# A change to a kernel

A Trainium2 kernel in Tile. Each change is traced through the code before it is run; then its result is given, and at the end why.

## The inputs

From the reference program:

~~~python
D_MODEL = 1024
BATCH = 1
SEQ = 256
DEPTH = 2
N_MIXERS = 2
N_SSM_LAYERS = (DEPTH + 1) // 2
N_ATTN_LAYERS = DEPTH // 2
SSM_WIDTH = D_MODEL
SSM_GROUP = 16
SSM_GROUPS = SSM_WIDTH // SSM_GROUP
SSM_STATE = 64
DT_MIN = 1e-3
DT_MAX = 1e-1
HEAD_DIM = 128
N_HEADS = D_MODEL // HEAD_DIM
ATTN_WIDTH = N_HEADS * HEAD_DIM
ROT_DIM = HEAD_DIM // 4
ROPE_THETA = 500000.0
MOBA_BLOCK = 256
MOBA_TOPK = 3
Q_CHUNK = 128
NORM_EPS = 1e-6
MLA_HEADS = 8
MLA_NOPE = 64
MLA_ROPE = 32
MLA_V = 64
MLA_Q_RANK = 256
MLA_KV_RANK = 128
Q_BLOCK = 128
CONV_CH = 512
CONV_WIDTH = 31
RET_HEADS = 4
RET_DK = 128
RET_DV = 256
RET_CHUNK = 128
FFN_HIDDEN = -(-8 * D_MODEL // (3 * 256)) * 256
N_BRANCH = 3
ROPE_BASE = 10000.0
EPS = 1e-6
IN_SPLITS = (MLA_Q_RANK, MLA_KV_RANK, MLA_ROPE, 2 * CONV_CH,
             RET_HEADS * RET_DK, RET_HEADS * RET_DK, RET_HEADS * RET_DV, RET_HEADS * RET_DV,
             N_BRANCH * D_MODEL)
_drawn_inputs = setup_inputs
def setup_inputs(seed=0):
    out = dict(first_inputs(seed))
    for name, value in second_inputs(seed + 1).items():
        if name != "x":
            out[name + "_2"] = value
    return out
def setup_inputs(seed=0):
    import zlib
    import numpy as np
    out = dict(_drawn_inputs(seed))
    spreads = {}
    factors = {'norm_g': 3.538,
     'ssm_a_re': 43.493,
     'ssm_b_glu': 8.0,
     'attn_q_gain': 8.0,
     'attn_k_gain': 8.0,
     'ln_ffn_post_2': 16.783,
     'mla_q_norm_2': 21.819,
     'mla_kv_norm_2': 8.0,
     'conv_ln_g_2': 22.512,
     'conv_ln_b_2': 23.856,
     'ret_gn_g_2': 27.552,
     'ln_mix_post_2': 8.0,
     'ln_ffn_pre_2': 3.658,
     'conv_b_dw_2': 8.0,
     'ret_decay_logits_2': 29.72}
    for name, (base, spread) in spreads.items():
        noise = np.random.default_rng([zlib.crc32(name.encode()), seed]).standard_normal(out[name].shape)
        drawn = base * np.exp(spread * noise) if base else spread * noise
        out[name] = __import__('jax').numpy.asarray(drawn.astype(out[name].dtype))
    for name, factor in factors.items():
        out[name] = (out[name] * factor).astype(out[name].dtype)
    return out
~~~

## The kernel

This version passes the check below. Parts that the changes do not touch are left out, as marked.

~~~python
from contextlib import ExitStack
from collections import deque
import itertools
import math
import numpy as np
import concourse.bass as bass
import concourse.tile as tile
from concourse import mybir
F32 = mybir.dt.float32
F32R = mybir.dt.float32r
I32 = mybir.dt.int32
AF = mybir.ActivationFunctionType
ALU = mybir.AluOpType
AX = mybir.AxisListType
PSUM = bass.MemoryType.PSUM
DRAM = bass.MemoryType.DRAM
EPS = 1e-6
TAPS = 3
AHEAD = 4
EARLY = 3
ORDER = "k1 z1 q0 k0 v0 z0 q1 v1".split()
RATES = [1, 1, 1, 1, 1, 1, 2, 2]
C = 512
KT = 2
TWO_PI_HI, TWO_PI_MID, TWO_PI_LO = 6.28125, 0.0019350051879882812, 3.019916050561733e-07
MAGIC = 12582912.0
def col_layout():
    off, n = {}, 0
    for name, w in (("norm_g", 16), ("mix_pre", 16), ("ffn_pre", 16), ("mcg", 6),
                    ("dw", 248), ("dwb", 8), ("cln_g", 8), ("cln_b", 8), ("b_glu", 8), ("d", 8)):
        off[name] = n
        n += w
    return off, n
def row_layout():
    off, n = {}, 0
    for name, w in (("q_gain", 128), ("k_gain", 128), ("decay", 16), ("inv_m", 16), ("inv_r", 64)):
        off[name] = n
        n += w
    return off, n
COL, NCOL = col_layout()
ROW, NROW = row_layout()
class Net:
    def __init__(self, ctx, tc, I):
        self.tc, self.nc, self.I = tc, tc.nc, I
        nc = self.nc
        pool = lambda name, bufs, **k: ctx.enter_context(tc.tile_pool(name=name, bufs=bufs, **k))
# ... lines 47 to 55 left out
        self.load_after = self.split_after = self.wi = None
        self.n = 0
    def stage(self, pages, temps, raws=0, halves=0):
        if getattr(self, "ctx0", None):
            self.ctx0.close()
        self.ctx0 = ExitStack()
        self.temps = temps
        self.wn, self.more = {}, {"raw": raws, "hi": halves, "lo": halves}
        self.bp = self.ctx0.enter_context(self.tc.tile_pool(name=self.nm("bp"), bufs=pages))
        self.sp = self.ctx0.enter_context(self.tc.tile_pool(name=self.nm("sp"), bufs=2))
    def xpage(self):
        return [self.xp.tile([128, 1024], F32, tag="x", name=self.nm("x")) for _ in range(2)]
    def nm(self, s):
        self.n += 1
        return f"{s}_{self.n}"
    def page(self, shape, name, dt=F32):
        assert int(np.prod(shape[1:])) <= 1024, shape
        return self.bp.tile(shape, dt, tag="q4", name=self.nm(name))
    def tmp(self, shape, tag, bufs=None, dt=F32):
        n = int(np.prod(shape[1:]))
        assert n <= 512, shape
        if n > 32:
            tag, bufs = "pg", self.temps
        elif n <= 8:
            tag, bufs = "t8", 32
        else:
            tag, bufs = "t32", 16
        return self.sp.tile(shape, dt, tag=tag, name=self.nm(tag), **({"bufs": bufs} if bufs else {}))
    def small(self):
        return self.sm.tile([128, C], F32, tag="sm", name=self.nm("sm"))
    def acc(self):
        return self.mm.tile([128, C], F32, tag="mm", name=self.nm("mm"))
    def pump(self):
        self.drain(self.soon)
        for _ in range(self.rate):
            if self.fill:
                self.fill.popleft()()
        for _ in range(self.rate2):
            if self.fill2:
                (self.fill2.popleft() or (lambda: None))()
    def drain(self, q):
        while q:
            q.popleft()()
# ... lines 99 to 112 left out
    def wbuf(self, tag):
        i = self.wn[tag] = self.wn.get(tag, -1) + 1
        more = self.more.get(tag, 0)
        pool, bufs = (self.wp, 4) if i % (4 + more) < 4 else (self.sp, more)
        return pool.tile([128, KT, C], F32 if tag == "raw" else F32R, tag=tag, name=self.nm(tag), bufs=bufs)
    def wtile(self, src, kn, nn, pre=True):
        if pre and self.pre:
            return self.pre.popleft()
        nc = self.nc
        raw, hi, lo = (self.wbuf(t) for t in ("raw", "hi", "lo"))
        r, h, l = raw[:, :kn, :nn], hi[:, :kn, :nn], lo[:, :kn, :nn]
        with self.tc.issue_after(self.load_after.ins) if self.load_after else ExitStack():
            nc.sync.dma_start(r, src.rearrange("(k p) n -> p k n", p=128))
        after = self.split_after
        if self.wi is not None:
            if self.wi >= EARLY:
                after = None, self.pn_split[1]
            self.wi += 1
            if self.wi == 12:
                self.wi = None
        with self.tc.issue_after(after[0].ins) if after and after[0] else ExitStack():
            nc.scalar.activation(h, r, AF.Copy)
        with self.tc.issue_after(after[1].ins) if after else ExitStack():
            self.last_lo = nc.vector.tensor_tensor(l, r, h.bitcast(F32), op=ALU.subtract)
        return hi, lo
    def mm3(self, out, xh, xl, wh, wl, first, last):
        nc = self.nc
        nc.tensor.matmul(out, xh, wh, start=first, stop=False)
        nc.tensor.matmul(out, xh, wl, start=False, stop=False)
        nc.tensor.matmul(out, xl, wh, start=False, stop=last)
    def gemm(self, xs, W, c0, ncols, evac, pts=None):
        KB = len(xs)
        pts = [self.acc(), self.acc()]
        for k0 in range(0, KB, KT):
# ... lines 147 to 157 left out
    def split(self, dh, dl, src, scale=None):
        nc = self.nc
        if scale is None:
            nc.scalar.activation(dh, src, AF.Copy)
            nc.vector.tensor_tensor(dl, src, dh.bitcast(F32), op=ALU.subtract)
        else:
            a = nc.scalar.activation(dh, src, AF.Copy if isinstance(scale, float) else AF.Identity, scale=scale)
            self.last_split = a, nc.vector.scalar_tensor_tensor(dl, src, scale, dh.bitcast(F32), op0=ALU.mult, op1=ALU.subtract)
    def transposed(self, t, row, pages, nb, gains=None, scale=None):
        nc = self.nc
        for b0 in range(0, nb, 4):
# ... lines 169 to 181 left out
    def pages(self, nb, name="xT"):
        return [(self.page([128, min(4, nb - b), 256], name + "h", F32R), self.page([128, min(4, nb - b), 256], name + "l", F32R))
                for b in range(0, nb, 4)]
    def blocks(self, pages):
        return [(h[:, b, :], l[:, b, :]) for h, l in pages for b in range(h.shape[1])]
# ... lines 187 to 205 left out
    def out_rows(self, xs, W, x, post, out=None):
        nc = self.nc
        KB = len(xs)
# ... lines 209 to 211 left out
        pts = [[self.acc(), self.acc()] for _ in range(2)]
        late = deque()
        def product(t, n, k0, kn, hi, lo):
            s = slice(t * 128, t * 128 + 128)
            for k in range(kn):
                xh, xl = xs[k0 + k]
                self.mm3(pts[t][n], xh[:, s], xl[:, s], hi[:, k, :], lo[:, k, :], k0 + k == 0, k0 + k == KB - 1)
        tiles = [(k0, n) for k0 in range(0, KB, KT) for n in range(2)]
        for i, (k0, n) in enumerate(tiles):
# ... lines 221 to 253 left out
    def rsqrt1(self, v):
        nc = self.nc
        ts, stt = nc.vector.tensor_scalar, nc.vector.scalar_tensor_tensor
        y, w, u, z, w2, r = (self.tmp([128, 1], "r1") for _ in range(6))
        ts(y.bitcast(I32), v.bitcast(I32), -0.5, 1597463007.0, op0=ALU.mult, op1=ALU.add)
        stt(w, y, v, y, op0=ALU.mult, op1=ALU.mult)
        stt(u, w, -10.0 / 3, w, op0=ALU.add, op1=ALU.mult)
        stt(z, u, 5.0, y, op0=ALU.add, op1=ALU.mult)
        stt(w2, z, v, z, op0=ALU.mult, op1=ALU.mult)
        stt(r, w2, -64.0 / 3, z, op0=ALU.add, op1=ALU.mult)
        return r
    def brow(self, src, n, tag):
        t = self.page([128, n], tag)
        self.nc.scalar.dma_start(t, src.to_broadcast([128, n]) if src.shape[0] == 1 else src)
        return t
    def consts(self):
        nc, I = self.nc, self.I
        first = self.cp.tile([128, 232], F32, name="first")
        nc.scalar.dma_start(first, I["c_first"])
        self.ident, self.g0, self.prm = first[:, :128], first[:, 128:136], first[:, 136:]
        self.col = self.cp.tile([128, NCOL], F32, name="colp")
        nc.scalar.dma_start(self.col, I["c_cols"])
    def consts2(self):
        nc, I = self.nc, self.I
        self.row = self.sp.tile([128, NROW], F32, tag="rowp", name="rowp", bufs=1)
        nc.scalar.dma_start(self.row, I["c_rows"].to_broadcast([128, NROW]))
        self.mask = self.sp.tile([128, 128], F32, tag="mask", name="mask", bufs=1)
        nc.scalar.dma_start(self.mask, I["c_mask"])
        self.rope1 = self.sp.tile([128, 2, 2, 16], F32, tag="rope1", name="rope1", bufs=1)
        nc.scalar.dma_start(self.rope1, I["c_rope1"])
    def colp(self, name, i, w):
        o = COL[name] + i * w
        return self.col[:, o:o + w]
    def rowp(self, name, w):
        o = ROW[name]
        return self.row[:, o:o + w]
    def sincos(self, out_c, out_s, ang, tag, after=None):
        nc = self.nc
        sh = list(ang.shape)
# ... lines 293 to 307 left out
    def tables2(self):
        nc, I = self.nc, self.I
        late = lambda: self.tc.issue_after(self.last_lo.ins)
        pos_i = self.sp.tile([128, 2], I32, tag="pos_i", name="pos_i", bufs=1)
        nc.scalar.dma_start(pos_i, I["positions_2"].rearrange("b (t p) -> p (b t)", p=128))
        pos = self.sp.tile([128, 2], F32, tag="pos", name="pos", bufs=1)
# ... lines 314 to 316 left out
        self.cs = self.sp.tile([128, 2, 2, 80], F32, tag="cs", name="cs", bufs=1)
# ... lines 318 to 338 left out
        self.lg = self.sp.tile([128, 16], F32, tag="lg", name="lg", bufs=1)
# ... lines 340 to 344 left out
        self.dist = self.sp.tile([128, 2, 2, 256], F32, tag="dist", name="dist", bufs=1)
# ... lines 346 to 350 left out
    def raw_tiles(self, W, c0, ncols, KB):
        return [W[k0 * 128:(k0 + KT) * 128, c0 + n0:c0 + n0 + C] for k0 in range(0, KB, KT) for n0 in range(0, ncols, C)]
    def load_raw(self):
        tag = ("raw", "hi", "lo")[self.raw_n % 3]
        self.raw_n += 1
        raw = self.wbuf(tag).bitcast(F32)
        self.nc.sync.dma_start(raw, self.todo.popleft().rearrange("(k p) n -> p k n", p=128))
        self.pre.append(raw)
    def gemm_raw(self, xs, ncols, evac, after=None):
        nc = self.nc
        pts = [self.acc() for _ in range(ncols // 256)]
        tiles = [(k0, n0) for k0 in range(0, len(xs), KT) for n0 in range(0, ncols, C)]
        def tile(k0, n0):
            def go(after=after):
                raw = self.pre.popleft()
                for b in range(4):
                    o = pts[n0 // 256 + b // 2][:, (b % 2) * 256:(b % 2) * 256 + 256]
                    for k in range(KT):
                        with self.tc.issue_after(after.ins) if after else ExitStack():
                            self.last_raw = nc.tensor.matmul(o, raw[:, k, b * 128:b * 128 + 128], xs[k0 + k], start=k0 + k == 0 and b % 2 == 0,
                                                             stop=k0 + k == len(xs) - 1, skip_group_check=True)
                if self.todo:
                    self.load_raw()
                self.pump()
                if (k0, n0) == tiles[-1]:
                    for b in range(ncols // 128):
                        evac(b, pts[b // 2][:, (b % 2) * 256:(b % 2) * 256 + 256])
            return go
        return [tile(*t) for t in tiles]
    def gemm_t(self, xs, W, c0, ncols, evac, order=None):
        KB = len(xs)
        nc = self.nc
        order = order or range(0, KB, KT)
        pts = [self.acc() for _ in range(ncols // 256)]
        for k0 in order:
            for n0 in range(0, ncols, C):
                hi, lo = self.wtile(W[k0 * 128:(k0 + KT) * 128, c0 + n0:c0 + n0 + C], KT, C)
                for b in range(4):
                    o = pts[n0 // 256 + b // 2][:, (b % 2) * 256:(b % 2) * 256 + 256]
                    for k in range(KT):
                        xh, xl = xs[k0 + k]
                        wh, wl = hi[:, k, b * 128:b * 128 + 128], lo[:, k, b * 128:b * 128 + 128]
                        first, last = k0 == order[0] and k == 0, k0 == order[-1] and k == KT - 1
                        nc.tensor.matmul(o, wh, xh, start=first and b % 2 == 0, stop=False, skip_group_check=True)
                        nc.tensor.matmul(o, wh, xl, start=False, stop=False, skip_group_check=True)
                        nc.tensor.matmul(o, wl, xh, start=False, stop=last, skip_group_check=True)
                self.pump()
        for b in range(ncols // 128):
            evac(b, pts[b // 2][:, (b % 2) * 256:(b % 2) * 256 + 256])
    def s5_params(self):
        nc = self.nc
# ... lines 402 to 404 left out
        mk = lambda n, k=1: self.sp.tile([128, k, 32], F32, tag="s5" + n, name="s5" + n, bufs=1)
# ... lines 406 to 426 left out
        pw = self.sp.tile([128, 3, 32, 5], F32, tag="s5pw", name="s5pw", bufs=1)
# ... lines 428 to 430 left out
        def neg(k, n):
            ts(pw[:, 0, :, k:k + n], pw[:, 2, :, k:k + n], -1.0, None, op0=ALU.mult)
        def times(out, a, n, re, im):
            sh = [128, 2, 32, n]
            m = [self.sp.tile(sh, F32, tag="s5m%d" % n, name=self.nm("s5m"), bufs=2) for _ in range(2)]
            tt(m[0], a[:, 1:3], re[:, None].to_broadcast(sh), op=ALU.mult)
            tt(m[1], a[:, 0:2], im[:, None].to_broadcast(sh), op=ALU.mult)
            tt(out, m[0], m[1], op=ALU.add)
        neg(1, 1)
        bc = lambda a, n: a.to_broadcast([128, 32, n])
        ts(nr, pw[:, 1, :, 1], -1.0, None, op0=ALU.add)
        for k, n in ((1, 1), (2, 2)):
            times(pw[:, 1:3, :, k + 1:k + 1 + n], pw[:, :, :, 1:1 + n], n, bc(pw[:, 1, :, k:k + 1], n), bc(pw[:, 2, :, k:k + 1], n))
            neg(k + 1, n)
        ni = pw[:, 2, :, 1]
# ... lines 446 to 452 left out
        pf = self.sp.tile([128, 2, 32, 4], F32, tag="s5pf", name="s5pf", bufs=1)
        times(pf, pw[:, :, :, 0:4], 4, bc(t1[:, 0, :, None], 4), bc(t1[:, 1, :, None], 4))
        ps = [self.sp.tile([128, 32, 4], F32, tag="s5ps", name="s5ps", bufs=2) for _ in range(2)]
        tt(ps[0], pf[:, 0], pf[:, 1], op=ALU.add)
        tt(ps[1], pw[:, 1, :, 1:5], pw[:, 2, :, 1:5], op=ALU.add)
        self.Pf, self.Pc = (pf[:, 0], pf[:, 1], ps[0]), (pw[:, 1, :, 1:5], pw[:, 2, :, 1:5], ps[1])
        self.a8 = self.sp.tile([128, 2, 64], F32, tag="s5a8", name="s5a8", bufs=1)
        self.Q = self.sp.tile([128, 3, 16, 32], F32, tag="s5Q", name="s5Q", bufs=1)
        for o in range(2):
            nc.scalar.activation(self.a8[:, o].rearrange("p (r a) -> p r a", r=2), pw[:, 1 - o:3 - o, :, 4], AF.Copy)
        nc.scalar.activation(self.Q[:, :, 0, :], pw[:, :, :, 4], AF.Copy)
        yield
    def s5_x(self, src, name):
        x = self.page([128, 2, 32, 16], name)
        self.nc.vector.tensor_tensor(x[:, 0], src[:, 1], src[:, 0], op=ALU.subtract)
        self.nc.vector.scalar_tensor_tensor(x[:, 1], src[:, 0], -1.0, src[:, 1], op0=ALU.mult, op1=ALU.subtract)
        return x
    def s5_pows(self):
        v, Q = self.nc.vector, self.Q
        for n in (1, 2, 4, 8):
            sh = [128, 2, n, 32]
            m = [self.sp.tile([128, 512], F32, tag="s5pr", name=self.nm("s5q"), bufs=2)[:, :64 * n].rearrange("p (o k a) -> p o k a", o=2, k=n)
                 for _ in range(2)]
            for i in range(2):
                for o in range(2):
                    v.tensor_tensor(m[i][:, o], Q[:, 1 - i + o, 0:n], Q[:, 1 + i, n - 1:n, :].to_broadcast([128, n, 32]), op=ALU.mult)
            v.tensor_tensor(Q[:, 1:3, n:2 * n], m[0], m[1], op=ALU.add)
            v.tensor_scalar(Q[:, 0, n:2 * n], Q[:, 2, n:2 * n], -1.0, None, op0=ALU.mult)
    def cprod(self, q, P, Z, Zx):
        s = slice(8 * q, 8 * q + 8)
        sh = [128, 8, 4, 16]
        pw = lambda a: a[:, s, :, None].to_broadcast(sh)
        zz = lambda a: a[:, s, None, :].to_broadcast(sh)
        k = [self.sp.tile(sh, F32, tag="cmv", name=self.nm("cm"), bufs=3) for _ in range(3)]
        tt = self.nc.vector.tensor_tensor
        tt(k[0], pw(P[2]), zz(Z[:, 0]), op=ALU.mult)
        tt(k[2], pw(P[1]), zz(Zx[:, 1]), op=ALU.mult)
        tt(k[1], pw(P[0]), zz(Zx[:, 0]), op=ALU.mult)
        return k
    def s5_w(self, q):
        k = self.cprod(q, self.Pf, self.bc[0], self.Bx)
        w = [self.ws[:, q, i] for i in range(2)]
        for i in range(2):
            self.nc.vector.tensor_tensor(w[i].rearrange("p a b -> p (a b)"), k[0].rearrange("p a b c -> p (a b c)"),
                                         k[2 - i].rearrange("p a b c -> p (a b c)"), op=ALU.add)
        return w
    def s5_wt(self, W, q, w, after):
        nc = self.nc
        for i in range(2):
            pt = self.small()
            with self.tc.issue_after(after.ins):
                for j in range(4):
                    nc.tensor.transpose(pt[:, j * 128:(j + 1) * 128], w[i][:, j], self.ident)
            nc.scalar.activation(W[i][q // 2][:, 4 * (q % 2):4 * (q % 2) + 4], pt.rearrange("p (j n) -> p j n", j=4), AF.Copy)
    def s5_c(self, cab, q):
        k = self.cprod(q, self.Pc, self.bc[1], self.Cx)
        s = slice(8 * (q % 2), 8 * (q % 2) + 8)
        for i in range(2):
            self.nc.scalar.activation(cab[i][q // 2][:, s, 0], self.bc[1][:, i, 8 * q:8 * q + 8], AF.Copy)
            self.last_c = self.nc.vector.tensor_tensor(cab[i][q // 2][:, s, 1:5], k[0], k[2 - i], op=ALU.add)
    def s5(self, x_in):
        nc, I = self.nc, self.I
        tt = nc.vector.tensor_tensor
        s5p = self.ctx0.enter_context(self.tc.tile_pool(name="s5p", bufs=1))
        dp = self.ctx0.enter_context(self.tc.tile_pool(name="s5d", bufs=1, space=DRAM))
        ud = dp.tile([1024, 256], F32, name="s5ud")
        kd = dp.tile([1024, 112], F32, name="s5kd")
        yd = dp.tile([1024, 256], F32, name="s5yd")
        x = self.xpage()
        for t in range(2):
            nc.sync.dma_start(x[t], x_in[t * 128:(t + 1) * 128, :])
        warm = self.sp.tile([128, 1], F32, tag="warm", name="warm", bufs=1)
        nc.gpsimd.memset(warm, 0.0)
# ... lines 526 to 528 left out
        self.todo = deque(self.raw_tiles(Win, 0, C, 8) + self.raw_tiles(Win, C, C, 8) + self.raw_tiles(Win, 2 * C, C, 8) + self.raw_tiles(Win, 3 * C, C, 8))
        self.bc = [self.page([128, 2, 32, 16], "s5bc") for _ in range(2)]
        for i in range(12):
            self.load_raw()
            if i in (0, 2):
                nc.sync.dma_start(self.bc[i // 2].rearrange("p r q c -> p (r q c)"), I["c_s5"][:, i // 2 * 1024:(i // 2 + 1) * 1024])
        hT = [self.page([128, 4, 256], "s5x") for _ in range(2)]
        xr = [self.page([128, 1024], "s5xr") for _ in range(2)]
# ... lines 537 to 546 left out
        for b in range(0, 8, 2):
            pt = self.small()
            for i in range(2):
                for t in range(2):
                    nc.tensor.transpose(pt[:, i * 256 + t * 128:i * 256 + t * 128 + 128], xr[t][:, (b + i) * 128:(b + i + 1) * 128], self.ident)
            for i in range(2):
                last = nc.scalar.activation(hT[(b + i) // 4][:, (b + i) % 4], pt[:, i * 256:(i + 1) * 256], AF.Identity, scale=g0[:, b + i:b + i + 1])
            if b == 0:
                with self.tc.issue_after(last.ins):
                    sincos()
        next(params)
        xs = [h[:, b] for h in hT for b in range(4)]
        zs = [self.xp.tile([128, 4, 256], F32, tag="x", name=self.nm("s5z")) for _ in range(2)]
        def ev_u(b, p):
            d = self.tmp([128, 4, 64], "s5u")
            nc.scalar.activation(d, p.rearrange("p (j t) -> p t j", t=4), AF.Copy)
            nc.sync.dma_start(ud[b * 128:(b + 1) * 128, :], d.rearrange("p t j -> p (t j)"))
        def ev_z(b, p):
            nc.scalar.activation(zs[b // 4][:, b % 4], p, AF.Copy)
        Bd = [self.page([128, 32, 32], "s5Bd") for _ in range(2)]
        zp = self.sp.tile([128, 48], F32, tag="s5zt", name="s5zt", bufs=1)
# ... lines 568 to 571 left out
        U = s5p.tile([128, 16, 2, 64], F32, name="s5U")
        uv = ud.rearrange("(q n c) (t j) -> q t c n j", q=2, c=16, t=4)
        nc.scalar.dma_start(kv[:, :, 0:48], zp[:, None, :].to_broadcast([128, 8, 48]))
        self.Bx = self.s5_x(self.bc[0], "s5Bx")
        self.ws = s5p.tile([128, 4 * 17 * 64], F32, tag="s5X", name="s5w")[:, :4096].rearrange("p (q i a b) -> p q i a b", q=4, i=2, a=4)
        ws = [self.s5_w(q) for q in range(4)]
        self.Cx = self.s5_x(self.bc[1], "s5Cx")
        cab = [[self.sp.tile([128, 16, 5, 16], F32, tag="s5cab", name=self.nm("s5cab"), bufs=4) for _ in range(2)] for _ in range(2)]
        for q in range(4):
            self.s5_c(cab, q)
        m16 = self.sp.tile([128, 16], F32, tag="s5m16", name="s5m16", bufs=1)
        dk = self.sp.tile([128, 8, 16], F32, tag="s5dk", name="s5dk", bufs=1)
        with self.tc.issue_after(self.last_c.ins):
            nc.vector.tensor_reduce(m16, self.ident.rearrange("p (b c) -> p c b", c=16), axis=AX.X, op=ALU.add)
            tt(dk, m16[:, None, :].to_broadcast([128, 8, 16]), self.colp("d", 0, 8)[:, :, None].to_broadcast([128, 8, 16]), op=ALU.mult)
            self.s5_pows()
        for q in range(4):
            for i in range(2):
                wv = ws[q][i].rearrange("p a (b n) -> p (a b) n", b=2)
                for g in range(2):
                    s = slice(g * 64, g * 64 + 64)
                    nc.scalar.activation(Bd[i][s, 8 * q:8 * q + 8, g * 16:g * 16 + 16], wv[s, :, 0:16], AF.Copy, scale=1.0 if i == 0 else -1.0)
        self.rate = 1
        for h in range(2):
            for go in self.gemm_raw(xs, 512, lambda b, p, h=h: ev_u(4 * h + b, p)):
                go()
            for t in range(4):
                r = h * 64 + (3 - t) * 16
                self.load_after = (nc.sync, nc.scalar)[t % 2].dma_start(U[r:r + 16].rearrange("p a g j -> p (a g) j"), uv[h, t])
        Wl = [[self.page([128, 8, 128], "s5W") for _ in range(2)] for _ in range(2)]
        for q in range(4):
            self.s5_wt(Wl, q, ws[q], self.last_raw)
        def taps():
            pt = self.small()
            for pg in range(8):
                for i in range(2):
                    for q4 in range(4):
                        pr = 2 * (4 * (pg % 4) + q4) + pg // 4
                        nc.tensor.matmul(pt[q4 * 32:q4 * 32 + 32, pg * 64:pg * 64 + 64], Bd[i][:, pr, :],
                                         cab[i][pr // 16][:, pr % 16, 0:4].rearrange("p l c -> p (l c)"),
                                         start=i == 0, stop=i == 1, skip_group_check=True, tile_position=(0, q4 * 32))
            K = self.tmp([128, 8, 64], "s5K")
            nc.scalar.activation(K, pt.rearrange("p (a n) -> p a n", a=8), AF.Copy)
            tt(K[:, :, 0:16], K[:, :, 0:16], dk, op=ALU.add)
            nc.scalar.dma_start(kv[:, :, 48:112], K)
            M = [self.page([128, 8, 2, 64], "s5M") for _ in range(2)]
            km = kd.rearrange("(q m c) n -> q c m n", q=2, c=16)
            for q in range(2):
                for t in range(4):
                    r = q * 64 + (3 - t) * 16
                    for h in range(2):
                        (nc.sync, nc.scalar)[h].dma_start(M[h][r:r + 16].rearrange("p a g n -> p (a g) n"), km[q][:, 16 * h:16 * h + 16, 48 - 16 * t:112 - 16 * t])
            return M
        X = s5p.tile([128, 4 * 17 * 64], F32, tag="s5X", name="s5X").rearrange("p (g s r a) -> p g s r a", g=4, s=17, r=2)
        nc.gpsimd.memset(X[:, 0, 0], 0.0)
        for q in range(2):
            r = slice(q * 64, q * 64 + 64)
            for h in range(2):
                for i in range(2):
                    pt = self.small()
                    for qq in range(8):
                        for g in range(2):
                            lx = nc.tensor.matmul(pt[g * 64:g * 64 + 64, qq * 64:qq * 64 + 64],
                                                  Wl[i][h][r, qq, g * 64:g * 64 + 64], U[r, 8 * h + qq, g, :],
                                                  start=True, stop=True, skip_group_check=True)
                    xo = X[:, :, 1:, i, 16 * h:16 * h + 16].rearrange("p g k (a q) -> p q a g k", q=2)[:, q]
                    nc.scalar.activation(xo, pt.rearrange("p (a g k) -> p a g k", a=8, g=4), AF.Copy, scale=1.0 if i == 0 else -1.0)
            if q == 0:
                M = taps()
        for k in range(1, 16):
            pr = self.sp.tile([128, 2, 4, 64], F32, tag="s5pr", name=self.nm("s5pr"), bufs=2)
            sh = [128, 4, 64]
            xp, xn = (X[:, :, s].rearrange("p g r a -> p g (r a)") for s in (k, k + 1))
# ... lines 645 to 647 left out
            tt(pv[:, 0], pv[:, 0], pv[:, 1], op=ALU.add)
            xo = X[:, :, k + 1].rearrange("p g r a -> p r g a")
            tt(xo, pr[:, :, :, 0:32], xo, op=ALU.add)
        for g in range(1, 4):
            if g == 1:
# ... lines 653 to 658 left out
                tt(pr[o][:, 0], pr[o][:, 0], pr[o][:, 1], op=ALU.add)
                if g < 3:
                    tt(X[:, g + 1, 0, o], pr[o][:, 0, 15], X[:, g, 16, o], op=ALU.add)
            for o in range(2):
                xo = X[:, g, 1:16, o]
                ls = tt(xo, pr[o][:, 0, :15], xo, op=ALU.add)
                self.split_after = last, ls
        Y = [self.page([128, 8, 2, 64], "s5Y") for _ in range(2)]
        def inside(h):
            pts = [self.small(), self.small()]
            for d in range(2):
                for qq in range(8):
                    for q in range(2):
                        g = (q + d) % 2
                        r = slice(q * 64, q * 64 + 64)
                        nc.tensor.matmul(pts[g][r, qq * 64:qq * 64 + 64], M[h][r, qq, g, :], U[r, 8 * h + qq, g, :],
                                         start=True, stop=True, skip_group_check=True)
            for g in range(2):
                nc.scalar.activation(Y[h][:, :, g, :], pts[g].rearrange("p (q j) -> p q j", j=64), AF.Copy)
        self.fill2 += [None] * 2 + [lambda h=h: inside(h) for h in range(2)]
        zg = deque()
        for h in range(2):
            zg += self.gemm_raw(xs, 512, lambda b, p, h=h: ev_z(4 * h + b, p))
        for i in range(7):
            zg.popleft()(lx)
        self.drain(self.fill2)
        gT = self.pages(8, "s5g")
        gf = [self.page([128, 4, 4, 64], "s5gf") for _ in range(2)]
        yw = yd.rearrange("(b p) n -> p b n", p=128)
        yv = yd.rearrange("(q n c) (t j) -> q t c n j", q=2, c=16, t=4)
        for h in range(2):
            pts = [self.small(), self.small()]
            for q, qq, i, g in itertools.product(range(2), range(8), range(2), range(2)):
                pr = 2 * (8 * h + qq) + q
                r = slice(g * 64, g * 64 + 64)
                lc = nc.tensor.matmul(pts[g][q * 64:q * 64 + 64, qq * 64:qq * 64 + 64].rearrange("p (g k) -> p g k", g=4),
                                      cab[i][pr // 16][r, pr % 16, 1:5].rearrange("p l c -> p (l c)"), X[r, :, 0:16, i, pr],
                                      start=i == 0, stop=i == 1, skip_group_check=True)
            if zg:
                zg.popleft()(lc)
            if h == 0:
                order = (0, 4, 2, 6)
                Wg = I["ssm_w_glu"][0]
                for k0, n0 in list(itertools.product(order, (0, C)))[:4]:
                    self.pre.append(self.wtile(Wg[k0 * 128:(k0 + KT) * 128, n0:n0 + C], KT, C, False))
            for g in range(2):
                nc.vector.tensor_tensor(Y[h][:, :, g, :], pts[g].rearrange("p (q j) -> p q j", j=64), Y[h][:, :, g, :], op=ALU.add)
            for q in range(2):
                for t in range(4):
                    r = q * 64 + t * 16
                    nc.sync.dma_start(yv[q, t][:, 16 * h:16 * h + 16], Y[h][r:r + 16].rearrange("p a g j -> p (a g) j"))
            for b in (2 * h, 2 * h + 4):
                y = self.tmp([128, 2, 4, 64], "s5y")
                nc.sync.dma_start(y.rearrange("p b t j -> p b (t j)"), yw[:, b:b + 2])
                i = b % 4
                g = gf[b // 4][:, i:i + 2]
# ... lines 715 to 718 left out
                nat = lambda a: a[:, i:i + 2, :].rearrange("p b (j t) -> p b t j", t=4)
                lg = nc.scalar.activation(nat(gh), g, AF.Copy)
                ll = nc.vector.tensor_tensor(nat(gl), g, nat(gh).bitcast(F32), op=ALU.subtract)
        self.split_after = lg0, ll0
        mT = self.pages(8, "s5m")
        hb = self.sp.tile([128, 8], F32, tag="s5hb", name="s5hb", bufs=1)
        with self.tc.issue_after(last.ins):
            nc.vector.tensor_scalar(hb, self.colp("b_glu", 0, 8), 0.5, None, op0=ALU.mult)
        def ev_glu(b, p):
            th = self.tmp([128, 256], "s5th")
            nc.scalar.activation(th, p, AF.Tanh, bias=hb[:, b:b + 1], scale=0.5)
            m = self.tmp([128, 256], "s5mm")
            nc.vector.tensor_tensor(m.rearrange("p (j t) -> p t j", t=4), gf[b // 4][:, b % 4],
                                    zs[b // 4][:, b % 4].rearrange("p (j t) -> p t j", t=4), op=ALU.mult)
            nc.vector.scalar_tensor_tensor(m, zt[b // 4][:, b % 4], 1.0, m, op0=ALU.add, op1=ALU.mult)
            nc.vector.scalar_tensor_tensor(m, th, 1.0, m, op0=ALU.add, op1=ALU.mult)
            mh, ml = (a[:, b % 4, :] for a in mT[b // 4])
            self.split(mh, ml, m, 0.25)
        zt = [self.page([128, 4, 256], "s5zt") for _ in range(2)]
        def tanh(h):
            with self.tc.issue_after(lg.ins):
                nc.scalar.activation(zt[h], zs[h], AF.Tanh, scale=0.5)
        self.fill2 += [lambda h=h: tanh(h) for h in range(2)]
        self.gemm_t(self.blocks(gT), I["ssm_w_glu"][0], 0, 1024, ev_glu, order)
        self.load_after = self.split_after = None
        return self.out_rows(self.blocks(mT), I["ssm_w_out"][0], x, None)
    def mix(self, l, x):
        nc, I = self.nc, self.I
# ... lines 747 to 749 left out
        W = I["w_in_2"][l]
# ... lines 751 to 759 left out
        def ev_gate(n):
            def ev(t, p):
                gate[t, n] = self.tmp([128, C], "gate", 6)
                nc.scalar.activation(gate[t, n], p, AF.Tanh, scale=hf(t))
            return ev
        def ev_y(i, n):
            def ev(t, p):
                d = mg[t][:, n * C:(n + 1) * C]
                if i == 0:
                    nc.vector.scalar_tensor_tensor(d, gate[t, n], 1.0, p, op0=ALU.add, op1=ALU.mult)
                else:
                    y = self.tmp([128, C], "mg_y")
                    nc.vector.scalar_tensor_tensor(y, gate[t, n], 1.0, p, op0=ALU.add, op1=ALU.mult)
                    nc.vector.tensor_tensor(d, d, y, op=ALU.add)
                if i == 1:
                    self.soon.append(lambda: self.transposed(t, d, mT[n:n + 1], 4, None, 0.5))
            return ev
        for i in (0, 2, 1):
            for n in range(2):
                self.gemm(xs, W, 4512 + i * 1024 + n * C, C, ev_gate(n))
            self.drain(self.fill2 if i == 2 else self.fill if i == 1 else None)
            for n in range(2):
                self.gemm(self.blocks(branches[i][1]), branches[i][0], n * C, C, ev_y(i, n))
        return self.out_rows(self.blocks(mT), I["w_out_2"][l], x, I["ln_mix_post_2"][l:l + 1, :])
    def conv(self, l, xs, W, hf):
        nc = self.nc
        aT = self.sp.tile([128, 4, 286], F32, tag="aT", name=self.nm("aT"), bufs=1)
# ... lines 787 to 789 left out
        def ev_a(t, p):
            ar[t] = self.tmp([128, C], "cv_a")
            nc.scalar.activation(ar[t], p, AF.Identity, scale=hf(t))
        def ev_g(t, p):
            th = self.tmp([128, C], "cv_t")
            nc.scalar.activation(th, p, AF.Tanh, scale=hf(t))
            nc.vector.scalar_tensor_tensor(th, th, 1.0, ar[t], op0=ALU.add, op1=ALU.mult)
            def turn():
                pt = self.small()
                for b in range(4):
                    nc.tensor.transpose(pt[:, b * 128:(b + 1) * 128], th[:, b * 128:(b + 1) * 128], self.ident)
                nc.scalar.activation(aT[:, :, 15 + t * 128:143 + t * 128], pt.rearrange("p (b n) -> p b n", b=4), AF.Copy)
            turn()
        self.gemm(xs, W, 416, C, ev_a)
# ... lines 804 to 810 left out
        def tap(b, w0, w1):
            for w in range(w0, w1):
                src = aT[:, b, w:w + 256]
                sc = dw[:, b * 31 + w:b * 31 + w + 1]
                if w == 0:
                    nc.vector.tensor_scalar(cacc[:, b, :], src, sc, dwb[:, b:b + 1], op0=ALU.mult, op1=ALU.add)
                else:
                    nc.vector.scalar_tensor_tensor(cacc[:, b, :], src, sc, cacc[:, b, :], op0=ALU.mult, op1=ALU.add)
        def norm(t):
            pt = self.small()
            for b in range(4):
                nc.tensor.transpose(pt[:, b * 128:(b + 1) * 128], cacc[:, b, t * 128:t * 128 + 128], self.ident)
# ... lines 823 to 832 left out
        def silu(b2):
            hg, hb = self.tmp([128, 4], "cv_hg"), self.tmp([128, 4], "cv_hb")
            nc.vector.tensor_scalar(hg, lng, 0.5, None, op0=ALU.mult)
            nc.vector.tensor_scalar(hb, lnb, 0.5, None, op0=ALU.mult)
            pt = self.small()
            for b in range(2):
                for t in range(2):
# ... lines 840 to 871 left out
    def mla_in(self, l, xs, W, rstd):
        nc = self.nc
        cT = self.pages(3, "mcT")
        kpe = self.sp.tile([128, 2, 32], F32, tag="kpe", name=self.nm("kpe"), bufs=1)
# ... lines 876 to 897 left out
    def mla(self, l, parts):
        nc, I = self.nc, self.I
# ... lines 900 to 903 left out
        def ev_q(c0, nn):
            def ev(t, p):
                nc.scalar.activation(qr[t][:, c0:c0 + nn], p, AF.Identity, scale=qrs[:, t:t + 1])
            return ev
        def ev_kv(g):
            def ev(t, p):
                pv = p.rearrange("p (h d) -> p h d", h=4)
                k = krs[:, t:t + 1]
                nc.scalar.activation(kr[t][:, 4 * g:4 * g + 4, :64], pv[:, :, :64], AF.Identity, scale=k)
                nc.scalar.activation(vr[:, t, 4 * g:4 * g + 4, :], pv[:, :, 64:], AF.Identity, scale=k)
            return ev
# ... lines 915 to 921 left out
        scale = 96.0 ** -0.5
        rsum = self.sp.tile([128, 2, 8], F32, tag="m_sum", name=self.nm("m_sum"), bufs=1)
        po, o, pTs = {}, {}, {}
        def rows(t):
            q4 = qr[t].rearrange("p (h d) -> p h d", h=8)
            co = self.cs[:, 0, t, None, :16].to_broadcast([128, 8, 16])
            si = self.cs[:, 1, t, None, :16].to_broadcast([128, 8, 16])
            self.rope_rows(q4[:, :, 64:80], q4[:, :, 80:96], q4[:, :, 64:80], q4[:, :, 80:96], co, si, "mr")
            nc.scalar.activation(kr[t][:, :, 64:], kpe[:, t, None, :].to_broadcast([128, 8, 32]), AF.Copy)
        def turn(t, g):
            q4 = qr[t].rearrange("p (h d) -> p h d", h=8)
            for src, dst in ((kr[t], kT), (q4, qT)):
                pt = self.small()
                for h in range(4):
                    nc.tensor.transpose(pt[:96, h * 128:(h + 1) * 128], src[:, 4 * g + h, :], self.ident)
                nc.scalar.activation(dst[g][:, :, t * 128:t * 128 + 128],
                                     pt[:96].rearrange("p (h n) -> p h n", h=4), AF.Copy)
        def score(h):
            ps = self.small()
            for t in range(2):
                nc.tensor.matmul(ps[:, t * 256:(t + 1) * 256], qT[h // 4][:, h % 4, t * 128:t * 128 + 128], kT[h // 4][:, h % 4, :], start=True, stop=True)
            mx = self.tmp([128, 2], "m_mx")
            nc.vector.tensor_reduce(mx, ps.rearrange("p (t k) -> p t k", t=2), axis=AX.X, op=ALU.max)
            nc.vector.tensor_scalar(mx, mx, -scale, None, op0=ALU.mult)
            pr = self.tmp([128, 2, 256], "m_p")
            for t in range(2):
                nc.scalar.activation(pr[:, t, :], ps[:, t * 256:(t + 1) * 256], AF.Exp, bias=mx[:, t:t + 1], scale=scale,
                                     accum_out=rsum[:, t, h:h + 1])
            pTs[h] = pr
# ... lines 951 to 992 left out
    def retention(self, l, xs, W, rstd, half, gn):
        nc, I = self.nc, self.I
# ... lines 995 to 998 left out
        def ev_qk(dst, f):
            def ev(t, p):
                cr = self.sp.tile([128, 2, 64], F32, tag="rcr", name=self.nm("rcr"), bufs=2)
# ... lines 1002 to 1006 left out
                def turn():
                    pt = self.small()
                    for h in range(4):
                        nc.tensor.transpose(pt[:, h * 128:(h + 1) * 128], r[:, h, :], self.ident)
                    nc.scalar.activation(dst[:, :, t * 128:t * 128 + 128], pt.rearrange("p (h n) -> p h n", h=4), AF.Copy)
# ... lines 1012 to 1015 left out
        def ev_v(n):
            def ev(t, p):
                nc.scalar.activation(vr[t][:, n * C:(n + 1) * C], p, AF.Identity, scale=rstd[:, t:t + 1])
            return ev
        def ev_g(n):
            def ev(t, p):
                s = slice(n * C, (n + 1) * C)
                th = self.tmp([128, C], "r_th")
                nc.scalar.activation(th, p, AF.Tanh, scale=half[:, t:t + 1])
                nc.vector.scalar_tensor_tensor(gs[t][:, s], th, 1.0, p, op0=ALU.add, op1=ALU.mult)
                nc.vector.tensor_tensor(gs[t][:, s], gs[t][:, s], gn[:, s], op=ALU.mult)
            return ev
        P, pos, on, mv = {}, {}, {}, {}
        retT = self.pages(8)
        def score(h):
            o = l * 8 + h
            p = self.tmp([128, 2, 256], "r_P")
            nc.vector.tensor_scalar(p, self.dist[:, 0], self.lg[:, o:o + 1], None, op0=ALU.mult)
            nc.vector.scalar_tensor_tensor(p, self.dist[:, 1], self.lg[:, o + 4:o + 5], p, op0=ALU.mult, op1=ALU.add)
            nc.scalar.activation(p, p, AF.Exp)
            ps = self.small()
            for m in range(2):
                nc.tensor.matmul(ps[:, m * 256:(m + 1) * 256], kT[:, h, m * 128:m * 128 + 128], qT[:, h, :], start=True, stop=True)
            nc.vector.tensor_tensor(p, ps.rearrange("p (m n) -> p m n", m=2), p, op=ALU.mult)
            P[h] = p
# ... lines 1041 to 1081 left out
    def moba(self, x):
        nc, I = self.nc, self.I
        hT, rstd, half = self.prenorm(x, self.colp("norm_g", 1, 8))
        xs = self.blocks(hT)
        W = I["attn_w_in"][0]
        T = {name: [self.page([128, 4, 256], "a" + name + "T") for _ in range(2)] for name in ("q", "k")}
# ... lines 1088 to 1103 left out
                def turn():
                    pt = self.small()
                    for h in range(4):
                        nc.tensor.transpose(pt[:, h * 128:(h + 1) * 128], r[:, h], self.ident)
                    nc.scalar.activation(T[name][n][:, :, t * 128:t * 128 + 128],
                                         pt.rearrange("p (h n) -> p h n", h=4), AF.Copy)
# ... lines 1110 to 1114 left out
        on = [self.page([128, 1024], "a_o") for _ in range(2)]
        def ev_v(n):
            def ev(t, p):
                nc.scalar.activation(vr[t][:, n * C:(n + 1) * C], p, AF.Identity, scale=rstd[:, t:t + 1])
            return ev
        def ev_z(n):
            def ev(t, p):
                s = slice(n * C, (n + 1) * C)
                th = self.tmp([128, C], "r_th")
                nc.scalar.activation(th, p, AF.Tanh, scale=half[:, t:t + 1])
                nc.vector.scalar_tensor_tensor(zs[t][:, s], th, 1.0, p, op0=ALU.add, op1=ALU.mult)
            return ev
        scale = 128.0 ** -0.5
        rsum = self.sp.tile([128, 2, 8], F32, tag="m_sum", name=self.nm("a_sum"), bufs=1)
# ... lines 1129 to 1144 left out
        def turn(h):
            pt = self.small()
            for i in range(3):
                nc.tensor.transpose(pt[:, i * 128:(i + 1) * 128], pr[h][:, i], self.ident)
            pT[h] = self.tmp([128, 3, 128], "a_pT")
            nc.scalar.activation(pT[h], pt[:, :384].rearrange("p (k t) -> p k t", k=3), AF.Copy)
# ... lines 1151 to 1167 left out
        def out(n, t):
            s = slice(n * C, (n + 1) * C)
            nc.vector.tensor_tensor(on[t][:, s], on[t][:, s], zs[t][:, s], op=ALU.mult)
            self.transposed(t, on[t][:, s], oT[n:n + 1], 4)
        f = self.fill2
        oT = self.pages(8)
        def scores(n):
            h = 4 * n
            return [lambda: score(h), lambda: score(h + 1), lambda: (score(h + 2), turn(h)), lambda: (score(h + 3), turn(h + 1)),
                    lambda: turn(h + 2), lambda: turn(h + 3)]
        def after(n, fn):
            return [lambda t=t: fn(n, t) for t in range(2)]
        col = lambda i, n: i * 1024 + n * C
        wait = [(("q0", "k0"), scores(0)), (("q1", "k1"), scores(1)), (("q0", "k0", "v0"), after(0, value)), (("q0", "k0", "v0", "z0"), after(0, out)),
                (("q1", "k1", "v1"), after(1, value)), (("q1", "k1", "v1", "z1"), after(1, out))]
        done = set()
        for i, g in enumerate(ORDER):
# ... lines 1185 to 1190 left out
            done.add(g)
            for w in list(wait):
                if done.issuperset(w[0]):
                    f += w[1]
# ... lines 1195 to 1198 left out
        nc, I = self.nc, self.I
# ... lines 1200 to 1207 left out
            def ev_g(t, p, sg=sg, nn=nn):
                sg[t] = self.tmp([128, C], "ff_g", 3)
                nc.scalar.activation(sg[t][:, :nn], p, AF.Silu, scale=rstd[:, t:t + 1])
            def ev_u(t, p, sg=sg, nn=nn, nb=nb, fp=fp):
                f = self.tmp([128, C], "ff_f", 2)
                nc.vector.scalar_tensor_tensor(f[:, :nn], p, rstd[:, t:t + 1], sg[t][:, :nn], op0=ALU.mult, op1=ALU.mult)
                self.soon.append(lambda: self.transposed(t, f, fp, nb))
# ... lines 1215 to 1218 left out
def _cols(a, w):
    a = np.asarray(a).reshape(-1, w, 128)
    return a.transpose(2, 0, 1).reshape(128, -1)
# ... lines 1222 to 1248 left out
_WEIGHTS = ["norm_g", "ssm_w_in", "ssm_w_glu", "ssm_w_out", "attn_w_in", "attn_w_out", "positions_2", "ln_mix_post_2", "ln_ffn_post_2",
            "ret_gn_g_2", "w_in_2", "mla_w_uq_2", "mla_w_ukv_2", "mla_w_o_2", "conv_w_pw_2", "ret_w_o_2", "w_out_2",
            "ffn_w_gate_2", "ffn_w_up_2", "ffn_w_down_2"]
def network(ctx, tc, I, x_in, out):
    net = Net(ctx, tc, I)
    net.stage(15, 4)
    net.consts()
    x = net.s5(x_in[0])
    net.stage(20, 10, 0, 2)
    net.consts2()
    x = net.moba(x)
    for l in range(2):
        x = net.mix(l, x)
        x = net.ffn(l, x, out[0] if l else None)
    net.ctx0.close()
def kernel(**inputs):
# ... lines 1265 to 1268 left out
    arrays, I = {}, {}
    for name, a in host.items():
        a = np.ascontiguousarray(a)
        arrays["in_" + name] = a
        I[name] = nc.dram_tensor("in_" + name, a.shape, mybir.dt.from_np(a.dtype), kind="ExternalInput").ap()
    out = nc.dram_tensor("out_0", (1, 256, 1024), F32, kind="ExternalOutput").ap()
# ... lines 1275 to 1279 left out
~~~

## The check

Each version is built for the chip and then run in the instruction-level simulator with its race detector on. The run must end, and the outputs must be finite and agree with the reference within bounds. A version can fail by a data race, a semaphore race, a deadlock, NaN or inf, wrong values, a read of memory that it has not written, or a refusal by the build. The simulator fills memory that was never written with NaN and refuses most reads of bytes that still belong to an earlier tile. Tile gives a tile its slot at its first write; tiles of one tag take their slots in the order in which the code first writes them, while other ready work may be reordered; a deadlock over slots is found when the kernel is built.

## Change 1, to the kernel above

~~~diff
--- before.py
+++ after.py
@@ -504,11 +504,12 @@
                 for j in range(4):
                     nc.tensor.transpose(pt[:, j * 128:(j + 1) * 128], w[i][:, j], self.ident)
             nc.scalar.activation(W[i][q // 2][:, 4 * (q % 2):4 * (q % 2) + 4], pt.rearrange("p (j n) -> p j n", j=4), AF.Copy)
-    def s5_c(self, cab, q):
+    def s5_c(self, cab, q, after):
         k = self.cprod(q, self.Pc, self.bc[1], self.Cx)
         s = slice(8 * (q % 2), 8 * (q % 2) + 8)
         for i in range(2):
-            self.nc.scalar.activation(cab[i][q // 2][:, s, 0], self.bc[1][:, i, 8 * q:8 * q + 8], AF.Copy)
+            with self.tc.issue_after(after.ins):
+                self.nc.scalar.activation(cab[i][q // 2][:, s, 0], self.bc[1][:, i, 8 * q:8 * q + 8], AF.Copy)
             self.last_c = self.nc.vector.tensor_tensor(cab[i][q // 2][:, s, 1:5], k[0], k[2 - i], op=ALU.add)
     def s5(self, x_in):
         nc, I = self.nc, self.I
@@ -578,7 +579,7 @@
         self.Cx = self.s5_x(self.bc[1], "s5Cx")
         cab = [[self.sp.tile([128, 16, 5, 16], F32, tag="s5cab", name=self.nm("s5cab"), bufs=4) for _ in range(2)] for _ in range(2)]
         for q in range(4):
-            self.s5_c(cab, q)
+            self.s5_c(cab, q, last)
         m16 = self.sp.tile([128, 16], F32, tag="s5m16", name="s5m16", bufs=1)
         dk = self.sp.tile([128, 8, 16], F32, tag="s5dk", name="s5dk", bufs=1)
         with self.tc.issue_after(self.last_c.ins):
@@ -597,7 +598,7 @@
                 go()
             for t in range(4):
                 r = h * 64 + (3 - t) * 16
-                self.load_after = (nc.sync, nc.scalar)[t % 2].dma_start(U[r:r + 16].rearrange("p a g j -> p (a g) j"), uv[h, t])
+                self.load_after = nc.sync.dma_start(U[r:r + 16].rearrange("p a g j -> p (a g) j"), uv[h, t])
         Wl = [[self.page([128, 8, 128], "s5W") for _ in range(2)] for _ in range(2)]
         for q in range(4):
             self.s5_wt(Wl, q, ws[q], self.last_raw)
@@ -620,7 +621,7 @@
                 for t in range(4):
                     r = q * 64 + (3 - t) * 16
                     for h in range(2):
-                        (nc.sync, nc.scalar)[h].dma_start(M[h][r:r + 16].rearrange("p a g n -> p (a g) n"), km[q][:, 16 * h:16 * h + 16, 48 - 16 * t:112 - 16 * t])
+                        nc.sync.dma_start(M[h][r:r + 16].rearrange("p a g n -> p (a g) n"), km[q][:, 16 * h:16 * h + 16, 48 - 16 * t:112 - 16 * t])
             return M
         X = s5p.tile([128, 4 * 17 * 64], F32, tag="s5X", name="s5X").rearrange("p (g s r a) -> p g s r a", g=4, s=17, r=2)
         nc.gpsimd.memset(X[:, 0, 0], 0.0)
@@ -635,7 +636,7 @@
                                                   Wl[i][h][r, qq, g * 64:g * 64 + 64], U[r, 8 * h + qq, g, :],
                                                   start=True, stop=True, skip_group_check=True)
                     xo = X[:, :, 1:, i, 16 * h:16 * h + 16].rearrange("p g k (a q) -> p q a g k", q=2)[:, q]
-                    nc.scalar.activation(xo, pt.rearrange("p (a g k) -> p a g k", a=8, g=4), AF.Copy, scale=1.0 if i == 0 else -1.0)
+                    lxa = nc.scalar.activation(xo, pt.rearrange("p (a g k) -> p a g k", a=8, g=4), AF.Copy, scale=1.0 if i == 0 else -1.0)
             if q == 0:
                 M = taps()
         for k in range(1, 16):
@@ -662,19 +663,24 @@
             for o in range(2):
                 xo = X[:, g, 1:16, o]
                 ls = tt(xo, pr[o][:, 0, :15], xo, op=ALU.add)
-                self.split_after = last, ls
+                self.split_after = lxa, ls
         Y = [self.page([128, 8, 2, 64], "s5Y") for _ in range(2)]
+        yp, on = {}, {}
+        def behind(m, h, g):
+            self.tc.add_manual_dep(m.ins, on[h, g].ins.name, mybir.DependencyInfo(mybir.DependencyClass.Sync, mybir.DependencyReason.DATA),
+                                   reason="two row tiles on one bank")
         def inside(h):
-            pts = [self.small(), self.small()]
+            yp[h] = [self.small(), self.small()]
             for d in range(2):
                 for qq in range(8):
                     for q in range(2):
                         g = (q + d) % 2
                         r = slice(q * 64, q * 64 + 64)
-                        nc.tensor.matmul(pts[g][r, qq * 64:qq * 64 + 64], M[h][r, qq, g, :], U[r, 8 * h + qq, g, :],
-                                         start=True, stop=True, skip_group_check=True)
-            for g in range(2):
-                nc.scalar.activation(Y[h][:, :, g, :], pts[g].rearrange("p (q j) -> p q j", j=64), AF.Copy)
+                        m = nc.tensor.matmul(yp[h][g][r, qq * 64:qq * 64 + 64], M[h][r, qq, g, :], U[r, 8 * h + qq, g, :],
+                                             start=True, stop=False, skip_group_check=True)
+                        if d and qq == 0:
+                            behind(m, h, g)
+                        on[h, g] = m
         self.fill2 += [None] * 2 + [lambda h=h: inside(h) for h in range(2)]
         zg = deque()
         for h in range(2):
@@ -687,22 +693,24 @@
         yw = yd.rearrange("(b p) n -> p b n", p=128)
         yv = yd.rearrange("(q n c) (t j) -> q t c n j", q=2, c=16, t=4)
         for h in range(2):
-            pts = [self.small(), self.small()]
+            pts = yp[h]
             for q, qq, i, g in itertools.product(range(2), range(8), range(2), range(2)):
                 pr = 2 * (8 * h + qq) + q
                 r = slice(g * 64, g * 64 + 64)
                 lc = nc.tensor.matmul(pts[g][q * 64:q * 64 + 64, qq * 64:qq * 64 + 64].rearrange("p (g k) -> p g k", g=4),
                                       cab[i][pr // 16][r, pr % 16, 1:5].rearrange("p l c -> p (l c)"), X[r, :, 0:16, i, pr],
-                                      start=i == 0, stop=i == 1, skip_group_check=True)
+                                      start=False, stop=i == 1, skip_group_check=True)
+                if q == qq == i == 0:
+                    behind(lc, h, g)
             if zg:
                 zg.popleft()(lc)
             if h == 0:
                 order = (0, 4, 2, 6)
                 Wg = I["ssm_w_glu"][0]
-                for k0, n0 in list(itertools.product(order, (0, C)))[:4]:
+                for k0, n0 in list(itertools.product(order, (0, C)))[:3]:
                     self.pre.append(self.wtile(Wg[k0 * 128:(k0 + KT) * 128, n0:n0 + C], KT, C, False))
             for g in range(2):
-                nc.vector.tensor_tensor(Y[h][:, :, g, :], pts[g].rearrange("p (q j) -> p q j", j=64), Y[h][:, :, g, :], op=ALU.add)
+                nc.scalar.activation(Y[h][:, :, g, :], pts[g].rearrange("p (q j) -> p q j", j=64), AF.Copy)
             for q in range(2):
                 for t in range(4):
                     r = q * 64 + t * 16
~~~

### Trace

1. Hunks in order.
 - `s5_c` gains `after`; its two ACT copies into `cab` (tag `s5cab`) sit in `issue_after(after.ins)`.
 - Its call passes `last`, the ACT copy into `hT`.
 - The `U` loads all go on `nc.sync`, so `load_after` is a sync DMA.
 - The `M` loads all go on `nc.sync`.
 - `lxa` names the ACT copy into `X`; `split_after` becomes `lxa, ls`.
 - `inside` keeps its two small PSUM tiles in `yp[h]`, uses `start=True, stop=False`, drops the copy to `Y`, and adds `behind` edges from `on[h, g]`.
 - The carry loop takes `pts = yp[h]` and uses `start=False` everywhere.
 - Three GLU tiles are prefetched instead of four.
 - `Y` is written by one ACT copy from PSUM instead of a VectorE add.

2. `s5_c`. Is `last` bound, and could the new edge close a cycle? `last` is assigned in the `for b in range(0, 8, 2)` transpose loop, earlier in the code; its inputs are `xr` and `g0`, neither of which needs `cab`. The edge points backward in ACT program order and closes no loop.

3. DMA queues. The `U` load reads `ud`, written by `ev_u` stores; the `M` load reads `kd`, written through `kv` by an ACT-issued DMA. The move to sync changes the issuer, while the RAW dependency through the DRAM tiles is still tracked. `load_after` is now on the engine of `wtile`'s load, so the edge takes effect; the GLU loads come later in the code and `U` needs none of them. No cycle.

4. `split_after = lxa, ls`. The last `lxa` is q=1, h=1, i=1. It precedes every `wtile` in `s5`. It waits on PE work on `Wl` and `U`, so a GLU split behind it can proceed.

5. Prefetch count. `order` is (0, 4, 2, 6), so three entries are (0,0), (0,512), (4,0). `gemm_t` walks the same sequence: its first three `wtile` calls pop `pre`, and the fourth, (4,512), loads from its own `src`. Are raw tiles left in `pre` that would be taken instead? Four column groups of four tiles give 16 raw loads and 16 pops; seven of the last eight run before the carry loop and the eighth runs at `zg.popleft()(lc)`, ahead of the prefetch. The queue holds only GLU pairs, so the pairing is right.

6. PSUM slots. `yp[0]` and `yp[1]` keep four small banks until the copies out. `gemm_t` over 1024 columns needs four `acc` banks, which with four small ones makes eight. The pool sizes are in the omitted part of `__init__`; that cannot be decided here. Between `inside(1)` and the carry for h=0, the printed lines first-write no other small tile: `ev_z` and `wtile` use none. `self.drain(self.fill2)` ensures both `yp` entries exist.

7. Bank collisions between row tiles. In `inside`, d=0 sends q=0 to bank g=0 and q=1 to bank g=1. At d=1, qq=0, q=0 the target is g=1, and `behind` names the last d=0 matmul there, (qq=7, q=1); q=1 then names (qq=7, q=0) on bank 0. The carry uses row tile g on bank g; at q=qq=i=0 each g is placed behind `on[h, g]`, the last d=1 matmul on that bank. Since matmuls complete in program order, the later ones follow too. The argument order is later instruction, then the earlier one's name; the text available does not settle that direction further.

8. Accumulation. Does the `inside` sum survive until the carry adds to it? Take bank g=0, q=0, partitions 0-63, d=0:
 - qq=0: `start=True`, columns 0:64 written, their bits set.
 - qq=1: `start=True` clears the bits of the whole 2 KiB bank on quadrants 0 and 1, then sets 64:128. Data in 0:64 stays, its bits are clear.
 - qq=4: after it only 256:320 is set.
 - qq=7: after it only 448:512 is set.
 The d=1 matmuls on this bank write partitions 64-127, other quadrants, and repeat the same pattern there. The Trainium skill's PSUM page gives this zero region: bank times the quadrants written, bits cleared but not data.

9. Now the carry, h=0, g=0, q=0.
 - qq=0, i=0, `start=False`: bits in 0:64 are clear, so the output overwrites the `inside` value and sets the bits. i=1 adds the second carry product. The result is carry alone.
 - qq=4: columns 256:320 are clear, with the same loss.
 - qq=7: 448:512 is set, so both i=0 and i=1 add. The result is complete.
 So seven of eight column blocks lose `M` times `U`, in both halves and both banks, for h=0 and h=1.

10. Could `start` clear only its own columns in this simulator? `gemm_raw` starts only at `b % 2 == 0` and relies on that start to clear columns 256:512 for b=1 in a reused bank. With a narrower clear, b=1 would add to old sums. The simulator follows the written bits, so the whole-bank reading stands. `skip_group_check=True` on both sets removes a group-check complaint.

11. Does anything restore the lost part? The VectorE add with `Y[h]` is gone, and `nc.scalar.activation(Y[h][:, :, g, :], pts[g]...)` merely copies the bank. The lost term is the tap product within a chunk, including the skip term `dk` added in `K[:, :, 0:16]`. It is a main part of the SSM output, and it flows through `yd`, the `gf` pages, the GLU and `out_rows`.

12. Remaining: `Y`. An fp32 PSUM read by ACT into SBUF is legal. `Y[h]` is first written by this copy and read by the `yv` stores afterwards. Its first write moves later: `M`, `Y`, `gT` and `gf` total 2+2+4+2 = 10 of 15 pages, plus two `hT`, so pages fit. All PSUM columns are written, so no uninitialised read or NaN arises.

13. Weighing: the dropped `inside` terms are certain on every schedule, finite and silent. The unseen small-pool size is a lesser risk of a slot deadlock, and the direction of the manual edge a smaller one. The forecast is finite outputs that differ from the reference beyond its bounds.

Verdict before the run: it gives wrong values (chance of passing: 5 in 100).

### Result

The version failed with a data race.

~~~text
PsumBankConflict: PSUM bank conflict (core 0): PE WRITE(sm_147_919) and the earlier PE WRITE(sm_147_919) both use PSUM bank 6, partitions 0-31, and nothing orders them: the earlier instruction is PE instruction #391 and engine PE is only synchronized with PE instructions through #304. PSUM collision: two Tensor Engine matmuls from different row tiles (stationary operands at SBUF partitions 0 and 64, tiling mode 64x64) write the same PSUM bank quadrant (partitions 0-63 and 0-63) without ordering. The PE array runs different row tiles of one tiling mode concurrently; on trn2 this is NRT error 1004 (PSUM_COLLISION) at 4 or more fp32 columns per matmul and silently wrong sums at 1-2 columns.
Prior Instruction I-950 :  PE Matmult out=[dt.float32@sm_147_919_set+448:[[512, 64], [1, 64]]] in=[dt.float32@s5U_248_set+960:[[2048, 64], [1, 64]], dt.float32@s5M_113_688_set+960:[[1024, 64], [1, 64]]] start_tensor_calc=True stop_tensor_calc=False tile_size=(64, 64) tile_position=(0, 0) 
Current Instruction I-1029 :  PE Matmult out=[dt.float32@sm_147_919_set:[[512, 64], [1, 64]]] in=[dt.float32@s5X_545_set+278528:[[4352, 64], [1088, 4], [64, 16]], dt.float32@s5cab_55_289_set+81936:[[1280, 64], [1, 64]]] start_tensor_calc=False stop_tensor_calc=False tile_size=(64, 64) tile_position=(64, 0) 
~~~

## Trying a fix

I-950 writes `sm_147` at column 448 from `U` and `M` at partition 0: `inside(0)`, d=1, qq=7, q=0, g=1, which is `on[0, 1]`. I-1029 writes partitions 0-63 of that bank from `X` at partition 64: the carry's first g=1 matmul. `behind(lc, h, g)` names exactly this pair, yet PE is synchronized only through #304, before #391. So step 7 fails: the manual edge yields no wait. Inside `inside`, d=0 and d=1 use different quadrants and need none.

A completion wait on PE is one repair. An ACT read of each bank between the two sets supplies it through tracked dependencies and keeps accumulation in PSUM. Steps 8 and 9 also hold: `start=True` at every qq clears earlier bits, so only qq=0 may start.

~~~diff
--- before.py
+++ after.py
@@ -666,8 +666,5 @@
                 self.split_after = lxa, ls
         Y = [self.page([128, 8, 2, 64], "s5Y") for _ in range(2)]
-        yp, on = {}, {}
-        def behind(m, h, g):
-            self.tc.add_manual_dep(m.ins, on[h, g].ins.name, mybir.DependencyInfo(mybir.DependencyClass.Sync, mybir.DependencyReason.DATA),
-                                   reason="two row tiles on one bank")
+        yp = {}
         def inside(h):
             yp[h] = [self.small(), self.small()]
@@ -677,9 +674,8 @@
                         g = (q + d) % 2
                         r = slice(q * 64, q * 64 + 64)
-                        m = nc.tensor.matmul(yp[h][g][r, qq * 64:qq * 64 + 64], M[h][r, qq, g, :], U[r, 8 * h + qq, g, :],
-                                             start=True, stop=False, skip_group_check=True)
-                        if d and qq == 0:
-                            behind(m, h, g)
-                        on[h, g] = m
+                        nc.tensor.matmul(yp[h][g][r, qq * 64:qq * 64 + 64], M[h][r, qq, g, :], U[r, 8 * h + qq, g, :],
+                                         start=qq == 0, stop=True, skip_group_check=True)
+            for g in range(2):
+                nc.scalar.activation(Y[h][:, :, g, 0], yp[h][g].rearrange("p (q j) -> p q j", j=64)[:, :, 0], AF.Copy)
         self.fill2 += [None] * 2 + [lambda h=h: inside(h) for h in range(2)]
         zg = deque()
@@ -701,6 +697,4 @@
                                       cab[i][pr // 16][r, pr % 16, 1:5].rearrange("p l c -> p (l c)"), X[r, :, 0:16, i, pr],
                                       start=False, stop=i == 1, skip_group_check=True)
-                if q == qq == i == 0:
-                    behind(lc, h, g)
             if zg:
                 zg.popleft()(lc)
~~~

Each ACT read takes one column of all eight blocks over 128 partitions, so it waits for both d passes, and the carry's first write to that bank waits for the read. One start per bank and quadrant pair leaves every block's bits set for the carry. The read lands in `Y`, which the final copy overwrites, so no space is added; `Y` is first written early again, as before the change. A later hidden fault is the main remaining risk. Chance of passing: 83 in 100.

The patched version passed the check.

The run confirms that the patched version clears the check; it was not run on a chip. The patch cures the fault: the ACT reads put a real wait between the two row tiles. It drops the manual edges, makes the carry's first matmul on each bank wait for that bank's read, and adds a small write to `Y` that the final copy overwrites. The same reads could stand just before the carry loop (not run). The kernel has to see to a wait here because the two sets share a PSUM tile: with a PSUM tile of its own for the carry, as before the change, the kernel need add none between these two sets. `start=qq == 0` and `stop=True` were not tested alone.

## Why change 1 failed

The Trainium skill's PSUM page gives the rule: different row tiles must not write one bank quadrant at the same time, and software has to order them. Tile gives two TensorE accesses to one bank queue order only. Before the change, the carry had its own small tiles, and ACT copied the `inside` banks out.

On a chip, an actual overlap risks error 1004. With other matmuls between the two, overlap is uncertain (not run). Separately, `start=True` at every `qq` loses sums on a chip by the same page's zero-region rule; `start=qq == 0` removes that.

The trace in hindsight. Step 7 went wrong. It closed the `g=1` carry with `behind(lc, h, g)` and "since matmuls complete in program order", though the argument direction was left unsettled and nothing showed that a manual edge between two PE instructions becomes a semaphore wait. The run showed no wait, but not whether direction or same-engine treatment was the reason. Completion order does not exclude overlap: the Trainium skill's TensorE page shows row tiles running together.

The printed slices show the hazard: `inside` puts row tile `q` on partitions `q * 64` of both banks, while the carry puts row tile `g` on bank `g`. The `d=1` edges of step 7 join writes to different quadrants of a bank, and the patched version passed without them. Step 13 then ranked the edge smallest, and its forecast of finite wrong values was not the failure that the run reported.

Steps 8 and 9 found a real second fault by the zero-region rule, which this run did not report; the patched version does not have it.

To carry over. When a change lets matmuls of different row tiles write one PSUM bank quadrant, look for a wait on the first set's completion before the second set, for example through another engine's access to the bank; program order does not establish one, and the manual edges between PE instructions did not give one here. Where the matmuls accumulate, check `start` against the whole bank in the quadrants that the matmul writes.
